# A change to a kernel

A Trainium2 kernel in raw Bass. Each change is traced through the code before it is run; then its result is given, and at the end why.

## The inputs

From the reference program:

~~~python
D_MODEL = 1024
BATCH = 1
SEQ = 256
DEPTH = 2
CHUNK = 64
Q_BLOCK = 128
N_A_LAYERS = DEPTH // 2
N_B_LAYERS = DEPTH - N_A_LAYERS
SSM_GROUP = 16
SSM_GROUPS = D_MODEL // SSM_GROUP
SSM_STATE = 64
DT_MIN = 0.001
DT_MAX = 0.1
N_HEADS = 16
QK_NOPE_DIM = 64
QK_ROPE_DIM = 32
V_HEAD_DIM = 64
Q_LORA_RANK = 256
KV_LORA_RANK = 256
ROPE_THETA = 10000.0
ATTN_SCALE = 1.0 / math.sqrt(QK_NOPE_DIM + QK_ROPE_DIM)
D_FF = ((8 * D_MODEL + 3 * 256 - 1) // (3 * 256)) * 256
EPS = 1e-6
DEPTH_2 = 1
N_META = 16
BLOCK_Q = 128
META_PAD = BLOCK_Q - N_META
ATTN_HEADS = 8
HEAD_DIM = 64
ATTN_WIDTH = ATTN_HEADS * HEAD_DIM
CONV_GROUPS = 8
CONV_WIDTH = 512
CONV_K = 3
D_FF_2 = 2816
NORM_EPS = 1e-6
IN_SPLITS = (ATTN_WIDTH, ATTN_WIDTH, ATTN_WIDTH, ATTN_HEADS,
             CONV_WIDTH, CONV_WIDTH, CONV_WIDTH, D_MODEL, D_MODEL)
IN_COLS = ATTN_WIDTH * 3 + ATTN_HEADS + CONV_WIDTH * 3 + D_MODEL * 2
_drawn_inputs = setup_inputs
def setup_inputs(seed=0):
    out = dict(first_inputs(seed))
    for name, value in second_inputs(seed + 1).items():
        if name != "x":
            out[name + "_2"] = value
    return out
def setup_inputs(seed=0):
    import zlib
    import numpy as np
    out = dict(_drawn_inputs(seed))
    spreads = {}
    factors = {'norm1_g': 8.0,
     'norm2_g': 4.294,
     's5_lam_re': 200.0,
     's5_log_dt': 2.708,
     's5_b_re': 3.537,
     's5_b_im': 3.44,
     's5_c_re': 3.438,
     's5_c_im': 3.49,
     's5_b_glu': 8.0,
     'kv_ada_b': 6.524,
     'kv_norm_g': 8.0,
     'kv_a_norm_g': 8.0,
     'k_nope_norm_g': 8.0,
     'k_rope_norm_g': 8.0,
     'mla_q_norm_g': 8.0,
     'mla_q_nope_norm_g': 8.0,
     'mla_q_rope_norm_g': 8.0,
     'b_forget_2': 95.088,
     'g_ffn2_post_2': 16.714,
     'meta_tokens_2': 6.545,
     'g_ffn1_pre_2': 8.0,
     'g_ffn1_post_2': 8.0,
     'g_mix_pre_2': 4.634,
     'g_mix_post_2': 7.512,
     'g_ffn2_pre_2': 3.071}
    for name, (base, spread) in spreads.items():
        noise = np.random.default_rng([zlib.crc32(name.encode()), seed]).standard_normal(out[name].shape)
        drawn = base * np.exp(spread * noise) if base else spread * noise
        out[name] = __import__('jax').numpy.asarray(drawn.astype(out[name].dtype))
    for name, factor in factors.items():
        out[name] = (out[name] * factor).astype(out[name].dtype)
    return out
~~~

## The kernel

This version passes the check below. Parts that the changes do not touch are left out, as marked.

~~~python
import math
import numpy as np
import concourse.bass as bass
from concourse import mybir
from contextlib import ExitStack
D = 1024
SEQ = 256
NMETA = 16
TALL = SEQ + NMETA
F = 2816
P = 128
KT = D // P
FT = F // P
# ... lines 14 to 17 left out
GROUPS, GCH, NST = 64, 16, 64
PAIRS = GROUPS // 2
CW = 512
CHUNK = 4
NCH = SEQ // CHUNK
# ... lines 23 to 38 left out
DOWN_K = (0, 6, 12, 17, 22)
ADA_FRONT = 10
ADA_FFN0 = (10, 11, 24, 25, 26, 27, 12, 13, 14, 15)
ADA_MLA = (16, 17, 18, 19, 20, 21, 22, 23)
C_ID, C_ONE1024, C_T, C_INV, C_EPS, C_HPI, C_ONE, C_SEL, C_HALF = 0, 128, 256, 320, 321, 322, 323, 324, 325
C_LATE = C_ONE256 = 336
C_BLK, C_ROT, C_TRI, C_MASK, C_END = 464, 592, 720, 1136, 1520
# ... lines 46 to 56 left out
    for q, (at, keys) in enumerate(QT2):
# ... lines 58 to 80 left out
def build(nc, A, out):
    fp32, i32, f32r = mybir.dt.float32, mybir.dt.int32, mybir.dt.float32r
    ALU, ACT, AX = mybir.AluOpType, mybir.ActivationFunctionType, mybir.AxisListType
    MUL, ADD, SUB = ALU.mult, ALU.add, ALU.subtract
    ctx = ExitStack()
    with ctx:
# ... lines 87 to 92 left out
        CN = sb("CN", [P, C_END])
# ... lines 94 to 102 left out
        CACT = sb("CACT", [P, KT])
# ... lines 104 to 113 left out
        PARTS = sb("PARTS", [P, ARENA_F], f32r)
        PS = ctx.enter_context(nc.psum_tensor("PS", [P, 8, 512], fp32))
        def arena(at, *shape, area=ARENA):
            n = 1
            for s in shape:
                n *= s
            v = area[:, at:at + n]
            if len(shape) == 2:
                v = v.rearrange("p (a b) -> p a b", b=shape[1])
            if len(shape) == 3:
                v = v.rearrange("p (a b c) -> p a b c", b=shape[1], c=shape[2])
            return v, at + n
        WH, at = arena(0, SLOTS, KT * 256, area=PARTS)
        S5_AT = at
        SDH, _ = arena(0, HEADS1, 2 * SEQ)
        HL, at = arena(at, KT, TALL, area=PARTS)
        LAYER_AT = at
        BTF, _ = arena(0, CHUNK * 2, KT * P)
        CRAW, _ = arena(3 * 2 * KT * P, 2, KT, P)
        BRAW, at = arena(S5_AT, 2, PAIRS, GCH)
        BTMP, at = arena(at, 2, PAIRS, GCH)
        CTF, at = arena(LAYER_AT, CHUNK * 2, KT * P)
        KW_AT = at
        KWF, at = arena(KW_AT, CHUNK, KT * P)
        BDK, at = arena(KW_AT, 2, 2 * PAIRS * 32)
        COS, at = arena(at, 4, KT, NCH)
        SIN, at = arena(at, 4, KT, NCH)
        RMUL, at = arena(at, PAIRS, NCH)
        CTMP, _ = arena(at - 3 * 4 * KT * NCH, 4, PAIRS, GCH)
        WORK, at = arena(at, 4, 512)
        BPOW, _ = arena(at - 4 * 512, 4, PAIRS, GCH)
        LAM, at = arena(at, 8, PAIRS)
        POW, at = arena(at, 2 * CHUNK, PAIRS)
        WPOW, at = arena(at, 2 * CHUNK, PAIRS)
        PTMP, at = arena(at, 4, 64)
        R4, at = arena(at, 2, PAIRS)
        ROWS_AT = ARENA_F - 2 * 512
        assert at <= ROWS_AT, at
        ROWS, _ = arena(ROWS_AT, 2, 512)
# ... lines 153 to 155 left out
        WORK0, _ = arena(S5_AT, 4, 512)
# ... lines 157 to 162 left out
        QH, at = arena(LAYER_AT, HEADS1, SEQ)
        KH, at = arena(at, HEADS1, SEQ)
        VT, at = arena(at, 2, HEADS1 * VDIM)
        HK, at = arena(at, KT, SEQ)
        OAH, _ = arena(at - KT * SEQ, KT, SEQ, area=PARTS)
        OAL, at = arena(at, KT, SEQ, area=PARTS)
        CKV, at = arena(at, 2, SEQ)
        QA, at = arena(at, 2, SEQ)
        KR, at = arena(at, 3, SEQ)
        COSQ, at = arena(at, SEQ)
        SINQ, at = arena(at, SEQ)
        SQH, at = arena(at, 2, 2 * SEQ)
        ROT, at = arena(at, 2 * SEQ)
        SM1, at = arena(at, 3, 3 * P)
        PT1, at = arena(at, 2, 3 * P)
        POSF, at = arena(at, 2, SEQ)
        assert at <= ROWS_AT
        POSI, at = arena(at, SEQ)
        assert at <= ROWS_AT
        POSI = POSI.bitcast(i32)
        YB, at = arena(LAYER_AT, KT, TALL)
        MIX_AT = at
        HIDH, at = arena(at, FT, TALL, area=PARTS)
# ... lines 186 to 194 stand in the diff
        HIDHP, HIDLP = (h.rearrange("p (j two) t -> p j two t", two=2) for h in (HIDH, HIDL))
        at = MIX_AT
        Q2, at = arena(at, 4, SEQ)
        K2, at = arena(at, 4, TALL)
        V2, at = arena(at, 3, HEADS2 * DH2)
        CB, at = arena(at, 4, SEQ)
        CC, at = arena(at, 4, TCONV)
        CU, at = arena(at, 4, TCONV)
        GAT, at = arena(at, 2 * KT, SEQ)
        FROW, at = arena(at, 6, TALL)
        FQ, at = arena(at, 2, HEADS2)
        FB, at = arena(at, HEADS2, 416)
        SM2, at = arena(at, 3, 416)
        PT2, at = arena(at, 2, 640)
        CBH, at = arena(at, 4, SEQ, area=PARTS)
        CBL, at = arena(at, 4, SEQ, area=PARTS)
        assert at <= ARENA_F, at
        O2H, _ = arena(LAYER_AT, 4, SEQ, area=PARTS)
        O2L, _ = arena(LAYER_AT + 4 * SEQ, 4, SEQ, area=PARTS)
# ... lines 214 to 219 left out
        eps, hpi, one = CN[:, C_EPS:C_EPS + 1], CN[:, C_HPI:C_HPI + 1], CN[:, C_ONE:C_ONE + 1]
# ... lines 221 to 227 left out
        UNITS = []
        AT = {}
# ... lines 230 to 238 left out
        FFN = {}
# ... lines 240 to 270 left out
        def down_unit(d):
            return (DOWN_K[d % 4 + 1] - DOWN_K[d % 4]) * 256
        def width(u):
            _, a, b = UNITS[u]
            if _ != "ffn":
# ... lines 276 to 278 left out
        def parts(u, kts, cols):
            return [w[:, u % SLOTS, 0:kts * cols].rearrange("p (k c) -> p k c", c=cols) for w in (WH, WL)]
        def slot(u, kts, cols):
            return RING[:, u % SLOTS, 0:kts * cols].rearrange("p (k c) -> p k c", c=cols)
# ... lines 283 to 290 stand in the diff
            rope_sin rope_ang meta_ready qk_copied v2_copied f_act f_dve f_ready fb_ready fq_ready fb_copied fq_copied
            gelu_hi w_hi w_lo norm_hi hid_hi hid_lo o_hi post_scaled q_cos mix_sum mix_hi conv_raw conv_hi o2_hi s2_ready s2_sb s2_max s2_exp s2_prob pt2_ready pt2_copied o2_ready o2_copied
            c_copied u_ready conv_ready gate_ready ya_ready mix_ready mix_part out_tr out_copied stored
            gate_scaled up_read shift_hi rc_ready rc_copied f_scaled gat_scaled yg_ready xo_ready xo_copied yo_ready row_std
            dve_step act_step pool_step""".split()
        ada_loaded = [sem(f"ada_loaded{h}") for h in range(2)]
        S = {n: sem(n) for n in names}
        R_INIT, R_GLU, R_FFN0, R_WO, R_FFN1, R_Y2, R_X2, R_YM, R_XM, R_Y3, R_X3 = range(11)
        NORM_IN = [R_INIT, R_GLU, R_FFN0, R_WO, R_FFN1, R_Y2, R_X2, R_YM, R_XM, R_Y3]
        STAT_BANK = [5, 4, 0, 7, 7, 0, 7, 4, 7, 4]
        N_TOK = [SEQ] * 4 + [TALL] * 3 + [SEQ] * 3
        FFN_TOK = [SEQ, SEQ, TALL, SEQ]
        FFNS = ["ffn0", "ffn1", "ffn2", "ffn3"]
        FFN_H = [1, 3, 4, 6]
        FFN_OUT = [R_FFN0, R_FFN1, R_Y2, R_Y3]
        MT = FT // 2
        ADA_SHIFT1, ADA_SCALE1, ADA_GATE1, ADA_SHIFT2, ADA_SCALE2, ADA_GATE2 = range(0, 48, 8)
# ... lines 308 to 312 left out
        ADA_LAST = ADA_FRONT + len(ADA_FFN0)
        def ada_unit(s):
            if s < ADA_FRONT:
                return 2 * s
            n = 2 * (s - ADA_LAST)
            return AT["ada_gap"] + n if n < 4 else AT["ada_late"] + n - 4
        KEYS = ((NMETA, P), (NMETA + P, P), (0, NMETA))
# ... lines 320 to 323 left out
        T_CH = CN[:, C_T:C_T + NCH].unsqueeze(1).broadcast_to([P, PAIRS, NCH])
# ... lines 325 to 328 left out
        def _(sp):
            def take(u, dst, src, iteration=None, per=4):
                if u >= SLOTS:
                    sp.wait_ge(S["unit_done"], u - SLOTS + 1 if iteration is None
                               else iteration * per + (u - SLOTS + 1))
                sp.dma_start(dst, src).then_inc(w_loaded[u % SLOTS], 16)
# ... lines 335 to 347 stand in the diff
                    sp.dma_start(CN[:, C_LATE:], A["consts"][:, C_LATE:]).then_inc(S["late_loaded"], 16)
                if u == SLOTS:
                    sp.wait_ge(S["vrow_zero"], 1)
                    for name, rows in VROWS:
                        src = A[name]
                        flat = src.rearrange(" ".join("abc"[:len(src.shape)]) + " -> (" + " ".join("abc"[:len(src.shape)]) + ")") \
                            if len(src.shape) > 1 else src
                        flat = flat.rearrange("(r c) -> r c", c=P)
                        at = VAT[name]
                        sp.dma_start(VROW[at % P:at % P + rows, at // P, :], flat).then_inc(S["vrow_loaded"], 16)
                    for at, parts in ((VAT["q96"], ("mla_q_nope_norm_g", "mla_q_rope_norm_g")),
                                      (VAT["k96"], ("k_nope_norm_g", "k_rope_norm_g"))):
                        for name, c0, n in zip(parts, (0, NOPE), (NOPE, ROPE)):
                            src = A[name] if len(A[name].shape) == 2 else A[name].unsqueeze(0)
                            sp.dma_start(VROW[at % P:at % P + 1, 1, c0:c0 + n], src).then_inc(S["vrow_loaded"], 16)
                view, kts, cols = UNITS[u]
                if view != "ffn":
                    take(u, slot(u, kts, cols), view)
                    u += 1
                    continue
                gate, g0, up, up0, down = FFN[kts]
                gate, up, down = (w.rearrange("p k (n c) -> p k n c", c=256) for w in (gate, up, down))
                def pair(j, q, i):
                    take(u + 2 * q, slot(u + 2 * q, KT, 256), gate[:, :, j + g0, :], i)
                    take(u + 2 * q + 1, slot(u + 2 * q + 1, KT, 256), up[:, :, j + up0, :], i)
                if kts == "ffn0":
                    for j in range(2):
# ... lines 375 to 391 stand in the diff
                        take(u + d, slot(u + d, k1 - k0, 256), down[:, k0:k1, i * 2 + d // 4, :], i, 8)
                u += 16
            for b in range(4):
                a, c = b // 2, b % 2 * 512
                sp.wait_ge(S["out_copied"], b + 1)
                sp.dma_start(out[0, a * P:(a + 1) * P, c:c + 512], OUTT[:, a, c:c + 512]).then_inc(S["stored"], 16)
            sp.wait_ge(S["stored"], 64)
        @block.gpsimd
        def _(pool):
# ... lines 401 to 410 left out
            def link(ins):
                steps[0] += 1
                ins.then_inc(S["pool_step"], 1)
                pool.wait_ge(S["pool_step"], steps[0])
            pool.wait_ge(S["b_loaded"], 32)
            pool.wait_ge(S["lam_pow"], 1)
            nc.gpsimd.tensor_tensor(RMUL[:, :, :], T_CH, LAM[:, 3, :].unsqueeze(2).broadcast_to([P, PAIRS, NCH]), MUL)\
                .then_inc(S["turn_low"], 1)
            for k in range(CHUNK):
                a_re, a_im = (POW[:, i * CHUNK + k, :].unsqueeze(2).broadcast_to([P, PAIRS, GCH]) for i in range(2))
                if k >= 1:
                    pool.wait_ge(S["b_pow"], 2 * k)
                if k >= 2:
                    pool.wait_ge(S["bd_exp"], k - 1)
                for i, (a, b, op) in enumerate(((0, 1, SUB), (1, 0, ADD))):
# ... lines 426 to 428 left out
                    nc.gpsimd.tensor_tensor(dst, dst, BTMP[:, i, :, :], op).then_inc(S["b_pow"], 1)
            pool.wait_ge(S["turn_cos"], 1)
# ... lines 431 to 442 left out
                nc.gpsimd.tensor_tensor(pc[:, :, 1, :], pc[:, :, 1, :], ps[:, :, 0, :], ADD).then_inc(S["s_done"], 1)
# ... lines 444 to 455 left out
        def _(act):
            steps = [0]
            def link(ins):
                steps[0] += 1
                ins.then_inc(S["act_step"], 1)
                act.wait_ge(S["act_step"], steps[0])
# ... lines 462 to 468 left out
            def std(n):
                T = N_TOK[n]
# ... lines 471 to 486 left out
            def shift(n, col):
                for m in range(KT):
                    act.wait_ge(S["norm_scaled"], KT * SCALED[n] + m + 1)
                    nc.scalar.activation(H[:, m, 0:SEQ], H[:, m, 0:SEQ], ACT.Identity,
                                         bias=MOD[:, col + m:col + m + 1]).then_inc(S["h_ready"], 1)
            def high(n, col=None):
                T = N_TOK[n]
                for m in range(KT):
                    act.wait_ge(S["norm_scaled"], KT * SCALED[n] + m + 1)
# ... lines 496 to 501 left out
            def w_high(u, i=None, at=None):
                n = 16 * (u // SLOTS + 1)
                act.wait_ge(w_loaded[u % SLOTS], n if i is None else i * 16 + n)
                w = width(u if at is None else at)
                nc.scalar.copy(WH[:, u % SLOTS, 0:w], RING[:, u % SLOTS, 0:w]).then_inc(S["w_hi"], 1)
# ... lines 507 to 509 left out
            def silu_ffn(f):
                T, u0, base = FFN_TOK[f], AT[FFNS[f]], MT * f
                def pair(j, p, q, i=None):
                    if f == 0:
                        act.wait_ge(S["unit_done"], j * 2 + (u0 + 2))
                        if not (isinstance(j, int) and j < 2):
                            act.wait_ge(S["hid_lo"], j + (base - 1))
                        ins = nc.scalar.activation(SG[:, p, :, 0:T], PS[:, 4 * p:4 * p + 2, 0:T], ACT.Silu)
                    else:
                        act.wait_ge(S["gate_scaled"], j + (base - MT + 1))
                        if f == 1:
                            for t in range(2):
                                ins = nc.scalar.activation(SG[:, p, t, 0:T], SG[:, p, t, 0:T], ACT.Silu, bias=GB[:, p, t:t + 1])
                        else:
                            ins = nc.scalar.activation(SG[:, p, :, 0:T], SG[:, p, :, 0:T], ACT.Silu)
                    ins.then_inc(S["silu_ready"], 1)
# ... lines 526 to 540 stand in the diff
                pair(0, 0, 0)
                pair(1, 1, 1)
                with act.Fori(1, 4) as i:
                    pair(i * 2, 0, 0, i)
                    pair(i * 2 + 1, 1, 1, i)
                for j in range(8, MT):
                    pair(j, j % 2, j)
                for d in range(4, 16):
                    w_high(u0 + 2 * MT + d)
# ... lines 550 to 553 left out
                    if f == 3 and d == 10:
                        for b in range(4):
                            act.wait_ge(S["xo_ready"], b + 1)
                            nc.scalar.copy(OUTT[:, b // 2, (b % 2) * 512:(b % 2) * 512 + 512], PS[:, b, :]).then_inc(S["xo_copied"], 1)
# ... lines 558 to 575 left out
            act.wait_ge(S["cact_ready"], 1)
            nc.scalar.activation(CACT[:, :], PS[:, 4, 0:KT], ACT.Silu).then_inc(S["cexp_ready"], 1)
            act.wait_ge(S["xt_ready"], 4)
# ... lines 579 to 600 stand in the diff
                for i, sign in enumerate((1.0, -1.0)):
                    for g in range(2):
                        rows = slice(64 * g, 64 * g + 64)
                        src = PS[rows, 2 * i:2 * i + 2, :].rearrange("p b (q g c) -> p (b q) g c", g=2, c=GCH)[:, :, g, :]
                        ins = nc.scalar.activation(CRE[rows, i, :, :], src, ACT.Copy, scale=sign)
                ins.then_inc(S["ct_used"], 1)
            def b_blocks(k):
                if k is None:
                    act.wait_ge(S["b_loaded"], 32)
                elif k >= 2:
                    act.wait_ge(S["bt_ready"], 2 * k - 2)
                for i in range(2):
                    if k is not None:
                        act.wait_ge(S["b_pow"], 2 * k + i + 1)
                    src = (BRAW if k is None else BPOW[:, 2 * (k % 2):2 * (k % 2) + 2, :, :])[:, i, :, :]
# ... lines 616 to 618 left out
                ins.then_inc(S["bd_zero" if k is None else "bd_exp"], 1)
            def c_blocks(k):
                act.wait_ge(S["c_pow"], k + 1)
# ... lines 622 to 625 left out
                ins.then_inc(S["ct_exp"], 1)
            def bt_out(k):
                for i in range(2):
                    act.wait_ge(S["bt_ready"], 2 * k + i + 1)
                    src = PS[:, 2 * i:2 * i + 2, :].rearrange("p b (k n) -> p (b k) n", n=P)
                    nc.scalar.copy(BT4[k][i], src).then_inc(S["bt_used"], 1)
            def k_out(d):
                act.wait_ge(S["k_ready"], d + 1)
                nc.scalar.copy(KW4[d], PS[:, 5:7, :].rearrange("p b (k c) -> p (b k) c", c=P)).then_inc(S["k_used"], 1)
            def gelu(kt):
                act.wait_ge(S["y_ready"], kt + 1)
                nc.scalar.activation(SQ[:, kt, 0:SEQ], PS[:, 5 + kt % 2, 0:SEQ], ACT.Gelu_apprx_tanh).then_inc(S["gelu_read"], 1)
                act.wait_ge(S["gelu_read"], kt + 1)
                nc.scalar.copy(HH[:, kt, 0:SEQ], SQ[:, kt, 0:SEQ]).then_inc(S["gelu_hi"], 1)
# ... lines 640 to 846 left out
        def _(dve):
            steps = [0]
            def link(ins):
                steps[0] += 1
                ins.then_inc(S["dve_step"], 1)
                dve.wait_ge(S["dve_step"], steps[0])
            V = nc.vector
            def rstd(n):
                dve.wait_ge(S["norm_std"], n + 1)
# ... lines 856 to 860 left out
            def low(n, gains, col=None):
                rstd(n)
                x, T = x_of(n), N_TOK[n]
                for m in range(KT + 2):
                    if m < KT:
                        V.scalar_tensor_tensor(SQ[:, m, 0:T], x[:, m, :], gains[:, m:m + 1], RSTD[:, 0:T], MUL, MUL)\
                            .then_inc(S["norm_scaled"], 1)
                    if m >= 2:
# ... lines 869 to 875 left out
                        ins.then_inc(S["h_ready"], 1)
            def rest(n, gains, m0, m1):
                x, T = x_of(n), N_TOK[n]
                for m in range(m0, m1):
                    dve.wait_ge(S["norm_hi"], KT * IN_PARTS[n] + m + 1)
                    V.scalar_tensor_tensor(HL[:, m, 0:T], x[:, m, :], gains[:, m:m + 1], HH[:, m, 0:T].bitcast(fp32), MUL, SUB)\
                        .then_inc(S["h_ready"], 1)
            def gains(name):
                return VEC[:, VAT[name]:VAT[name] + KT]
            def w_low(u, i=None, at=None):
                n = SPLIT_AT[u] + 1
                dve.wait_ge(S["w_hi"], n if i is None else i * 4 + n)
                w = width(u if at is None else at)
                V.tensor_tensor(WL[:, u % SLOTS, 0:w], RING[:, u % SLOTS, 0:w], WH[:, u % SLOTS, 0:w].bitcast(fp32), SUB)\
                    .then_inc(S["w_lo"], 1)
# ... lines 891 to 901 stand in the diff
                        up = SQ[:, 2 * p:2 * p + 2, 0:T]
                        dve.wait_ge(S["unit_done"], j * 2 + (u0 + 1))
                        if f == 1:
                            V.tensor_copy(GB[:, p, 0:2], PS[:, 4 * p:4 * p + 2, T])
                        V.tensor_tensor(SG[:, p, :, 0:T], PS[:, 4 * p:4 * p + 2, 0:T], by_token, MUL).then_inc(S["gate_scaled"], 1)
                        dve.wait_ge(S["unit_done"], j * 2 + (u0 + 2))
# ... lines 908 to 911 left out
                        dve.wait_ge(S["up_read"], j + (base - MT + 1))
                        if f == 1:
                            for t in range(2):
                                ins = V.scalar_tensor_tensor(SG[:, p, t, 0:T], up[:, t, :], GB[:, p, 2 + t:3 + t], SG[:, p, t, 0:T], ADD, MUL)
# ... lines 916 to 920 left out
                    V.tensor_tensor(HIDLP[:, j, :, 0:T], SG[:, p, :, 0:T], HIDHP[:, j, :, 0:T].bitcast(fp32), SUB)\
                        .then_inc(S["hid_lo"], 1)
# ... lines 923 to 933 left out
                for j in range(8, MT):
                    pair(j, j % 2, j)
            def down_used(f, gate_col=None, following=None):
                u0 = AT[FFNS[f]] + 2 * MT
                for m in range(KT):
                    if m % 2 == 0:
                        c = m // 2
                        if c < 3:
                            for d in range(4 * c + 4, 4 * c + 7):
# ... lines 943 to 948 stand in the diff
                    if gate_col is None:
                        V.tensor_copy(YB[:, m, 0:T], y).then_inc(S["res_ready"], 1)
                        if f == 3:
                            V.tensor_scalar(H[:, m, 0:T], y, GH[:, 2, m:m + 1], None, MUL).then_inc(S["yg_ready"], 1)
                    else:
                        V.scalar_tensor_tensor(X[:, m, NMETA:], y, MOD[:, gate_col + m:gate_col + m + 1],
                                               X[:, m, NMETA:], MUL, ADD).then_inc(S["res_ready"], 1)
                    if f == 1 and m % 2:
                        rest(4, gains("g_ffn1_pre_2"), m - 1, m + 1)
                    if m % 2 and m < KT - 1:
                        w_low(u0 + 4 * (m // 2) + 7)
            posts = [0]
            def post(n, k, following, following_gains):
# ... lines 962 to 964 left out
                for m in range(KT + 2):
# ... lines 966 to 968 left out
                    if 1 <= m <= KT:
                        dve.wait_ge(S["post_scaled"], posts[0] * KT + m)
                        V.tensor_tensor(x[:, m - 1, :], x[:, m - 1, :], y[:, m - 1, :], ADD).then_inc(S["res_ready"], 1)
# ... lines 972 to 1009 left out
                V.tensor_copy(X[:, 2 * b:2 * b + 2, NMETA:], PS[:, b, :].rearrange("p (m t) -> p m t", m=2)).then_inc(S["res_ready"], 2)
            def modulation(c0, c1, raw=None):
                link(V.tensor_tensor(MOD[:, c0:c1], PS[:, 7, c0:c1] if raw is None else raw, VEC[:, c0:c1], ADD))
# ... lines 1013 to 1046 left out
            V.tensor_copy(X[:, :, 0:NMETA], PS[:, 6, 0:KT * NMETA].rearrange("p (m t) -> p m t", m=KT)).then_inc(S["meta_used"], 1)
# ... lines 1048 to 1061 left out
                V.tensor_tensor(t[2], t[2], t[3], SUB).then_inc(S["c_pow"], 1)
# ... lines 1063 to 1083 left out
            V.tensor_scalar(f, f, 0.5, -0.5, ALU.min, ALU.max).then_inc(S["turn_cos"], 1)
# ... lines 1085 to 1094 left out
            def scan(kt):
# ... lines 1096 to 1102 left out
                ins.then_inc(S["scan_ready"], 1)
                dve.wait_ge(S["scan_ready"], kt + 1)
# ... lines 1105 to 1107 left out
                ins.then_inc(S["z_ready"], 1)
            dve.wait_ge(S["b_pow"], 2 * CHUNK)
            for kt in range(4):
                turned_in(kt)
            dve.wait_ge(S["k_ready"], 1)
# ... lines 1113 to 1115 left out
            ins.then_inc(S["k_used"], 1)
# ... lines 1117 to 1128 left out
            dve.wait_ge(S["ada_cols"], ADA_FRONT)
            modulation(16, 4 * ADA_FRONT)
# ... lines 1131 to 1134 left out
            for m in range(KT):
# ... lines 1136 to 1138 left out
                V.scalar_tensor_tensor(X[:, m, NMETA:], v, MOD[:, ADA_GATE1 + m:ADA_GATE1 + m + 1], X[:, m, NMETA:], MUL, ADD)\
                    .then_inc(S["res_ready"], 1)
                if m in (1, 3):
                    w_lows("ffn0", m // 2)
# ... lines 1143 to 1154 stand in the diff
            R = slice(NOPE, QK1)
            dve.wait_ge(S["pos_loaded"], 16)
            link(V.tensor_copy(POSF[R, 0, :], POSI[R, :]))
            link(V.tensor_scalar(POSF[R, 0, :], POSF[R, 0, :], CN[R, C_INV:C_INV + 1], None, MUL))
            link(V.tensor_scalar(POSF[R, 1, :], POSF[R, 0, :], 1.0 / TWO_PI, MAGIC, MUL, ADD))
            link(V.tensor_scalar(POSF[R, 1, :], POSF[R, 1, :], MAGIC, None, SUB))
            for c in (C1, C2, C3):
                link(V.scalar_tensor_tensor(POSF[R, 0, :], POSF[R, 1, :], -c, POSF[R, 0, :], MUL, ADD))
# ... lines 1163 to 1175 left out
            dve.wait_ge(S["ada_cols"], ADA_LAST + 2)
# ... lines 1177 to 1195 left out
            for s in range(18):
                if s < 16:
                    rows, v, _ = pair_of(s)
# ... lines 1199 to 1395 left out
                V.tensor_copy(YB[:, m, 0:SEQ], PS[:, m % 4, 0:SEQ]).then_inc(S["res_ready"], 1)
# ... lines 1397 to 1410 left out
        def _(pe):
            def mm(o, lhsT, rhs, start, stop):
                return nc.tensor.matmul(o, lhsT, rhs, start=start, stop=stop)
            def loaded(u, i=None):
                n = 16 * (u // SLOTS + 1)
                pe.wait_ge(w_loaded[u % SLOTS], n if i is None else i * 16 + n)
            def stat(n):
                T = N_TOK[n]
                for m in range(KT):
                    pe.wait_ge(S["norm_sq"], KT * n + m + 1)
                    ins = mm(PS[:, STAT_BANK[n], 0:T], ones1024, SQ[:, m, 0:T], m == 0, m == KT - 1)
                ins.then_inc(S["norm_stat"], 1)
            def linear(u, banks, src, T, first=None, k0=0):
                loaded(u)
                _, kts, cols = UNITS[u]
# ... lines 1426 to 1431 left out
                ins.then_inc(S["unit_done"], 1)
            def split(u, i=None, per=4):
                n = SPLIT_AT[u] + 1
                pe.wait_ge(S["w_lo"], n if i is None else i * per + n)
            def mm3(o, w, x, start, stop):
                (wh, wl), (xh, xl) = w, x
                mm(o, wl, xh, start, False)
                mm(o, wh, xh, False, False)
                return mm(o, wh, xl, False, stop)
            def linear3(u, banks, src, T, first=None):
                split(u)
                _, kts, cols = UNITS[u]
                w = parts(u, kts, cols)
                for t, b in enumerate(banks):
                    for k in range(kts):
                        if first is not None and t == 0:
                            pe.wait_ge(S[first[0]], first[1] + k + 1)
                        ins = mm3(PS[:, b, 0:T] if isinstance(b, int) else b, [v[:, k, t * P:(t + 1) * P] for v in w],
# ... lines 1450 to 1489 stand in the diff
                w = [parts(v, KT, 256) for v in (u, u + 1)]
                for k in range(KT):
                    pe.wait_ge(S["h_ready"], first + k + 1)
                    for side in sides:
                        for t in range(2):
                            ins = mm3(PS[:, 2 * side + t, 0:T], [v[:, k, t * P:(t + 1) * P] for v in w[side]],
                                      [v[:, k, 0:T] for v in src], k == 0, k == KT - 1)
                        if k == KT - 1:
                            ins.then_inc(S["unit_done"], 1)
            def ffn(f):
                T, u0, hb = FFN_TOK[f], AT[FFNS[f]], MT * f
                TM = T + 2 if f == 1 else T
                def gate_up(j, q, p, i=None, first=None):
                    if not (isinstance(j, int) and j < 2):
                        if f == 0:
# ... lines 1505 to 1520 stand in the diff
                        for t in range(2):
                            for k in range(KT):
                                if first is not None and side == 0 and t == 0:
                                    pe.wait_ge(S["h_ready"], first + k + 1)
                                ins = mm3(PS[:, 4 * p + 2 * side + t, 0:TM], [v[:, k, t * P:(t + 1) * P] for v in w],
                                          [v[:, k, 0:TM] for v in (HH, HL)], k == 0, k == KT - 1)
                        ins.then_inc(S["unit_done"], 1)
                if f == 0:
                    gate_up(0, 0, 0, first=KT * FFN_H[f])
                else:
                    if f == 1:
                        pe.wait_ge(S["res_ready"], KT * R_WO + 6)
# ... lines 1533 to 1539 left out
                if f == 0:
                    for j in range(2, MT):
                        gate_up(j, j, j % 2)
                else:
                    with pe.Fori(1, MT // 2) as i:
                        gate_up(i * 2, 0, 0, i)
                        gate_up(i * 2 + 1, 1, 1, i)
                    gate_up(MT - 1, MT - 1, 0)
# ... lines 1548 to 1555 stand in the diff
                    w = parts(u, k1 - k0, 256)
                    for t in range(2):
                        for k in range(k0, k1):
# ... lines 1559 to 1564 stand in the diff
                            pe.wait_ge(S["res_ready"], KT * FFN_OUT[f] + 2 * c - 2)
                            pe.wait_ge(S["yg_ready"], 2 * c - 2)
                        for h in range(4):
                            if c == 0 and h == 3:
                                pe.wait_ge(S["hid_lo"], hb + MT)
                            if c == 3 and h == 2:
                                token_major(0, 6)
                            down(c, None, h)
# ... lines 1573 to 1576 left out
                                    ins = nc.tensor.transpose(PS[:, b, m * P:(m + 1) * P], X[:, 4 * (b % 2) + m, t0:t0 + P], ident)
                                ins.then_inc(S["xo_ready"], 1)
                    token_major(6, 8)
                    return
# ... lines 1581 to 1588 stand in the diff
                            down(c, i, h)
            def token_major(m0, m1):
                pe.wait_ge(S["xo_copied"], 4)
# ... lines 1592 to 1598 left out
                for m in range(m0, m1):
                    pe.wait_ge(S["norm_sq"], KT * 9 + m + 1)
                    for a in range(2):
                        ins = mm(PS[:, STAT_BANK[9] + a, SEQ:SEQ + 1], SQ[:, m, a * P:(a + 1) * P], ones1024[:, 0:1], m == 0, m == KT - 1)
                if m1 == KT:
                    ins.then_inc(S["norm_stat"], 1)
# ... lines 1605 to 1608 left out
            for m in range(KT):
# ... lines 1610 to 1612 left out
                if m % 2:
                    ins.then_inc(S["xt_ready"], 1)
# ... lines 1615 to 1639 left out
            def bt_of(k):
                for i in range(2):
# ... lines 1642 to 1646 left out
                    for kt in range(KT):
                        src = BDK[:, k % 2, (i * KT + kt) * P:(i * KT + kt + 1) * P]
# ... lines 1649 to 1673 left out
            def taps(d):
# ... lines 1675 to 1684 left out
                for kt in range(KT):
                    for i in range(2):
                        for q in range(4):
                            rows = slice(32 * q, 32 * q + 32)
                            c0 = kt % 4 * P + 32 * q
# ... lines 1690 to 1750 left out
            def project(s):
# ... lines 1752 to 1756 left out
                cols, per, rows, src = (1024, 128, NOPE, CKV) if kv else (768, QK1, QK1, QA)
# ... lines 1758 to 1760 left out
                for j in range(2):
                    c0 = (2 * i + j) * per
# ... lines 1763 to 1890 left out
            def turn(g):
# ... lines 1892 to 1894 left out
                for kt, qt, bank, c0 in ((0, 0, 2, 0), (0, 1, 2, P), (1, 1, 2, 2 * P), (2, 0, 3, 0), (2, 1, 3, P)):
                    k0, keys = KEYS[kt]
# ... lines 1897 to 1973 left out
~~~

## The check

Each version is built for the chip and then run in the instruction-level simulator with its race detector on. The run must end, and the outputs must be finite and agree with the reference within bounds. A version can fail by a data race, a semaphore race, a deadlock, NaN or inf, wrong values, a read of memory that it has not written, or a refusal by the build. The simulator fills memory that was never written with NaN and refuses most reads of bytes that still belong to an earlier tile.

## Change 1, to the kernel above

~~~diff
--- before.py
+++ after.py
@@ -186,9 +186,7 @@
         HIDL, at = arena(at, FT, TALL, area=PARTS)
         AD_AT = ROWS_AT - 2 * KT * 256
         assert at <= AD_AT
-        ADW, _ = arena(AD_AT, 2, KT * 256)
-        MODR, at = arena(at, 4 * len(ADA_FFN0))
-        assert at <= AD_AT
+        ADW, _ = arena(AD_AT, KT, 512)
         OUTT, _ = arena(AD_AT, 2, D)
         GB = SMALL[:, 40:48].rearrange("p (a b) -> p a b", a=2)
         RC = SMALL[:, 48:52]
@@ -283,8 +281,8 @@
         w_loaded = [sem(f"w_loaded{s}") for s in range(SLOTS)]
         names = """unit_done rope_used const_loaded x_loaded meta_loaded vrow_zero vrow_loaded c_loaded s5_loaded b_loaded cm_loaded pos_loaded bf_loaded
             tr_ready tr_used lam_ready lam_used bt_ready bt_used ct_ready ct_used bd_zero cact_ready late_loaded cexp_ready lrow_dve lrow_act
-            lam_pow b_pow c_pow ct_exp bd_exp k_ready k_used r_ready turn_low s_done gelu_read ada_rows
-            mod_raw scan_ready z_ready meta_used row_copied ada_cols turn_sin turn_cos xt_ready res_ready norm_sq norm_stat norm_std norm_scaled h_ready
+            lam_pow b_pow c_pow ct_exp bd_exp k_ready k_used r_ready turn_low s_done gelu_read ada_sum
+            scan_ready z_ready meta_used row_copied ada_cols turn_sin turn_cos xt_ready res_ready norm_sq norm_stat norm_std norm_scaled h_ready
             ada_used bu_ready prod_ready v_ready y_ready gelu_ready sig_ready
             silu_ready hid_ready kv_sq kv_stat kv_std kv_norm kr_rot kr_done hp_proj hp_sq hp_stat hp_ln hp_raw hp_std hp_scaled hp_rot hp_done
             v_copied hk_scaled hk_ready s_ready s_sb smax_ready exp_ready prob_ready pt_ready pt_copied o_ready o_copied
@@ -335,13 +333,11 @@
             sp.dma_start(CN[:, 0:C_LATE], A["consts"][:, 0:C_LATE]).then_inc(S["const_loaded"], 16)
             sp.dma_start(XIN[:, :, :], A["x"][0].rearrange("(a p) c -> p a c", p=P)).then_inc(S["x_loaded"], 16)
             def ada_load(n):
-                s = ADA_FFN0[n]
+                s, h = ADA_FFN0[n // 2], n % 2
                 w, at = (ADA0, s) if s < 12 else (ADA1, s - 12) if s < 24 else (ADA_KV, s - 24)
-                if n >= 1:
-                    sp.wait_ge(S["ada_rows"], n)
-                for h in range(2):
-                    sp.dma_start(ADW[:, h, :].rearrange("p (k c) -> p k c", c=256), w[:, :, at * 512 + h * 256:at * 512 + (h + 1) * 256])\
-                        .then_inc(ada_loaded[h], 16)
+                if n >= 2:
+                    sp.wait_ge(S["ada_sum"], n - 1)
+                sp.dma_start(ADW[:, 4 * h:4 * h + 4, :], w[:, 4 * h:4 * h + 4, at * 512:(at + 1) * 512]).then_inc(ada_loaded[h], 16)
             u = 0
             while u < len(UNITS):
                 if u == 2:
@@ -375,17 +371,26 @@
                         pair(j, j, None)
                     sp.wait_ge(S["y_ready"], KT)
                     ada_load(0)
+                    ada_load(1)
                     for j in range(MT):
                         if j + 2 < MT:
                             pair(j + 2, j + 2, None)
-                        if j + 1 < len(ADA_FFN0):
-                            ada_load(j + 1)
+                        if j + 3 < MT:
+                            ada_load(j + 2)
                 else:
                     with sp.Fori(0, MT // 2) as i:
                         for q in range(2):
                             pair(i * 2 + q, q, i)
                     pair(MT - 1, MT - 1, None)
                 u += 2 * MT
+                if kts == "ffn0":
+                    for d in range(16):
+                        k0, k1 = DOWN_K[d % 4], DOWN_K[d % 4 + 1]
+                        take(u + d, slot(u + d, k1 - k0, 256), down[:, k0:k1, d // 4, :])
+                        if d in (0, 1, 5, 7, 9, 11, 13, 14, 15):
+                            ada_load(MT + (0, 1, 5, 7, 9, 11, 13, 14, 15).index(d))
+                    u += 16
+                    continue
                 with sp.Fori(0, 2) as i:
                     for d in range(8):
                         k0, k1 = DOWN_K[d % 4], DOWN_K[d % 4 + 1]
@@ -526,15 +531,10 @@
                     w_high(u0 + 2 * q + 4, i)
                     act.wait_ge(S["hid_ready"], j + (base + 1))
                     nc.scalar.copy(HIDHP[:, j, :, 0:T], SG[:, p, :, 0:T]).then_inc(S["hid_hi"], 1)
-                    if f == 0 and j < len(ADA_FFN0):
-                        row_copy(ADA_FRONT + j)
                     w_high(u0 + 2 * q + 5, i)
                 if f == 0:
                     for j in range(MT):
                         pair(j, j % 2, j)
-                    n = len(ADA_FFN0)
-                    act.wait_ge(S["ada_cols"], ADA_FRONT + n)
-                    nc.scalar.copy(MODR[:, 4 * n - 4:4 * n], PS[:, 6, 0:4]).then_inc(S["mod_raw"], 1)
                     for d in range(4, 16):
                         w_high(u0 + 2 * MT + d)
                     return
@@ -579,22 +579,10 @@
             squares(0)
             half = [CN[:, C_HALF + g:C_HALF + g + 1] for g in range(2)]
             def row_copy(s):
-                if s < ADA_FRONT or s >= ADA_LAST:
-                    act.wait_ge(S["unit_done"], ada_unit(s) + 2)
-                else:
-                    act.wait_ge(S["ada_rows"], s - ADA_FRONT + 1)
+                act.wait_ge(S["unit_done"], ada_unit(s) + 2)
                 if s >= 2:
                     act.wait_ge(S["ada_cols"], s - 1)
-                if ADA_FRONT <= s < ADA_FRONT + len(ADA_FFN0):
-                    n = s - ADA_FRONT
-                    b = 4 * ((n + 1) % 2) + 2
-                    if n >= 1:
-                        act.wait_ge(S["ada_cols"], s)
-                        nc.scalar.copy(MODR[:, 4 * n - 4:4 * n], PS[:, b, 0:4])
-                    src = PS[:, b:b + 2, SEQ:]
-                else:
-                    src = PS[:, 4 if s < ADA_FRONT else 7, :].rearrange("p (h c) -> p h c", h=2)
-                nc.scalar.copy(ROWS[:, s % 2, :].rearrange("p (h c) -> p h c", h=2), src).then_inc(S["row_copied"], 1)
+                nc.scalar.copy(ROWS[:, s % 2, :], PS[:, 4 if s < ADA_FRONT else 7, :]).then_inc(S["row_copied"], 1)
             def c_compact():
                 act.wait_ge(S["meta_used"], 1)
                 act.wait_ge(S["ct_ready"], 1)
@@ -891,11 +879,28 @@
             def w_lows(label, *which):
                 for n in which:
                     w_low(AT[label] + n)
+            def ada_sum(n):
+                s, h = n // 2, n % 2
+                acc = ROWS[:, s % 2, :]
+                dve.wait_ge(ada_loaded[h], 16 * (s + 1))
+                if h == 0 and s >= 2:
+                    dve.wait_ge(S["ada_cols"], ADA_FRONT + s - 1)
+                if h == 1:
+                    dve.wait_ge(S["ada_sum"], n)
+                for k in range(4 * h, 4 * h + 4):
+                    if k == 0:
+                        ins = V.tensor_scalar(acc, ADW[:, k, :], CACT[:, k:k + 1], None, MUL)
+                    else:
+                        ins = V.scalar_tensor_tensor(acc, ADW[:, k, :], CACT[:, k:k + 1], acc, MUL, ADD)
+                    if k % 4 < 3:
+                        link(ins)
+                ins.then_inc(S["ada_sum"], 1)
             def ffn(f):
                 T, u0, base = FFN_TOK[f], AT[FFNS[f]], MT * f
                 by_token = RSTD[:, 0:T].unsqueeze(1).broadcast_to([P, 2, T])
                 def pair(j, p, q, i=None):
                     if f == 0:
+                        ada_sum(j)
                         dve.wait_ge(S["silu_ready"], j + (base + 1))
                         ins = V.tensor_tensor(SG[:, p, :, 0:T], SG[:, p, :, 0:T], PS[:, 4 * p + 2:4 * p + 4, 0:T], MUL)
                     else:
@@ -943,6 +948,9 @@
                                 w_low(u0 + d)
                         elif following is not None:
                             w_lows(following, *((0, 1) if f == 2 else (0,)))
+                        if f == 0:
+                            for n in ((11, 12, 13), (14, 15), (16, 17), (18, 19))[c]:
+                                ada_sum(n)
                         dve.wait_ge(S["unit_done"], u0 + 4 * c + 4)
                     T = FFN_TOK[f]
                     y = PS[:, 4 + m % 4, 0:T]
@@ -1143,12 +1151,14 @@
             low(1, GS[:, 1, :], ADA_SHIFT2)
             w_lows("ffn0", 2, 3)
             ffn(0)
-            dve.wait_ge(S["mod_raw"], 1)
-            for c0, c1, at in ((40, 48, 0), (96, 112, 8), (48, 64, 24)):
-                modulation(c0, c1, MODR[:, at:at + c1 - c0])
+            dve.wait_ge(S["ada_cols"], ADA_FRONT + 5)
+            modulation(40, 48, PS[:, 2, SEQ:SEQ + 8])
+            down_used(0, ADA_GATE2)
+            dve.wait_ge(S["ada_cols"], ADA_LAST)
+            for c0, c1, at in ((96, 112, 8), (48, 64, 24)):
+                modulation(c0, c1, PS[:, 2, SEQ + at:SEQ + at + c1 - c0])
             gain(2, 48 + ADA_SCALE1, VAT["norm1_g"] + KT)
             link(gain(4, KV_SCALE, VAT["kv_norm_g"]))
-            down_used(0, ADA_GATE2)
             rstd(2)
             scaled(2, GS[:, 4, :], HK, "hk_scaled")
             scaled(2, GS[:, 2, :], H, "norm_scaled")
@@ -1450,40 +1460,36 @@
                                   [v[:, k, 0:T] for v in src], k == 0, k == kts - 1)
                 ins.then_inc(S["unit_done"], 1)
             def ada_rows(s):
-                n = s - ADA_FRONT
-                ring = s < ADA_FRONT or s >= ADA_LAST
                 if s >= 1:
-                    pe.wait_ge(S["row_copied"], s if ring else s - 1)
+                    pe.wait_ge(S["row_copied"], s if s < ADA_FRONT else s - len(ADA_FFN0))
                 for h in range(2):
-                    if ring:
-                        u = ada_unit(s) + h
-                        loaded(u)
-                        w = slot(u, KT, 256)
-                    else:
-                        pe.wait_ge(ada_loaded[h], 16 * (n + 1))
-                        w = ADW[:, h, :].rearrange("p (k c) -> p k c", c=256)
-                    b, c0 = (4 if s < ADA_FRONT else 7, h * 256) if ring else (4 * ((n + 1) % 2) + 2 + h, SEQ)
+                    u = ada_unit(s) + h
+                    loaded(u)
+                    w = slot(u, KT, 256)
+                    b, c0 = 4 if s < ADA_FRONT else 7, h * 256
                     for k in range(KT):
                         g = slice(32 * (k % 4), 32 * (k % 4) + 32)
                         ins = mm(PS[g, b, c0:c0 + 256], CACT[:, k:k + 1].broadcast_to([P, 32]), w[:, k, :], k < 4, k >= 4)
-                    if ring:
-                        ins.then_inc(S["unit_done"], 1)
-                    elif h == 1:
-                        ins.then_inc(S["ada_rows"], 1)
+                    ins.then_inc(S["unit_done"], 1)
             def ada_cols(s):
                 if s < ADA_FRONT:
                     b, at = 7, 4 * s
                 elif s < ADA_LAST:
-                    b, at = 4 * ((s - ADA_FRONT) % 2) + 2, 0
+                    b, at = 2, SEQ + 4 * (s - ADA_FRONT)
                 elif s < ADA_LAST + 2:
                     b, at = 6, 384 + 4 * (s - ADA_LAST)
                 else:
                     b, at = 2, 384 + 4 * (s - ADA_LAST - 2)
-                pe.wait_ge(S["row_copied"], s + 1)
+                from_sums = ADA_FRONT <= s < ADA_LAST
+                if from_sums:
+                    pe.wait_ge(S["ada_sum"], 2 * (s - ADA_FRONT) + 2)
+                else:
+                    pe.wait_ge(S["row_copied"], s + 1 if s < ADA_FRONT else s + 1 - len(ADA_FFN0))
                 if s >= 4:
                     pe.wait_ge(S["ada_used"], 1)
+                pick = one if from_sums else CN[:, C_SEL:C_SEL + 1]
                 for m in range(4):
-                    ins = mm(PS[:, b, at + m:at + m + 1], ROWS[:, s % 2, m * P:(m + 1) * P], CN[:, C_SEL:C_SEL + 1], True, True)
+                    ins = mm(PS[:, b, at + m:at + m + 1], ROWS[:, s % 2, m * P:(m + 1) * P], pick, True, True)
                 ins.then_inc(S["ada_cols"], 1)
             def outer(u, src, T, first, sides):
                 split(u + sides[-1])
@@ -1505,16 +1511,11 @@
                             pe.wait_ge(S["hid_ready"], j + (hb - 1))
                         else:
                             pe.wait_ge(S["up_read"], j + (hb - MT - 1))
-                    step = ADA_FRONT + q - 1 if f == 0 and q >= 1 else None
-                    if step is not None:
-                        ada_rows(step)
-                        if q >= 2:
-                            ada_cols(step - 1)
+                    if f == 0 and q >= 2 and q % 2 == 0:
+                        ada_cols(ADA_FRONT + q // 2 - 1)
                     for side in range(2):
                         u = u0 + 2 * q + side
                         split(u, i)
-                        if side == 1 and step is not None:
-                            pe.wait_ge(S["row_copied"], step + 1)
                         if f >= 1 and isinstance(j, int) and j == 1 and side == 1:
                             pe.wait_ge(S["norm_std"], FFN_NORM[f] + 1)
                         w = parts(u, KT, 256)
@@ -1548,8 +1549,6 @@
                 u0 += 2 * MT
                 pe.wait_ge(S["hid_ready"], hb + MT - 1)
                 pe.wait_ge(S["hid_lo"], hb + MT - 1)
-                if f == 0:
-                    ada_cols(ADA_FRONT + len(ADA_FFN0) - 1)
                 def down(c, i, h):
                     u, k0, k1 = u0 + 4 * c + h, DOWN_K[h], DOWN_K[h + 1]
                     split(u, i, 8)
@@ -1559,6 +1558,19 @@
                             ins = mm3(PS[:, 4 + 2 * (c % 2) + t, 0:T], [v[:, k - k0, t * P:(t + 1) * P] for v in w],
                                       [v[:, k, 0:T] for v in (HIDH, HIDL)], k == 0, k == FT - 1)
                     ins.then_inc(S["unit_done"], 1)
+                if f == 0:
+                    for c in range(4):
+                        if c >= 2:
+                            pe.wait_ge(S["res_ready"], KT * R_FFN0 + 2 * c - 2)
+                        for s in ((), (5, 6), (7,), (8,))[c]:
+                            ada_cols(ADA_FRONT + s)
+                        for h in range(4):
+                            if c == 0 and h == 3:
+                                pe.wait_ge(S["hid_lo"], hb + MT)
+                            if c == 3 and h == 3:
+                                ada_cols(ADA_FRONT + 9)
+                            down(c, None, h)
+                    return
                 if f == 3:
                     for c in range(4):
                         if c >= 2:
@@ -1581,8 +1593,6 @@
                 with pe.Fori(0, 2) as i:
                     for c in range(2):
                         pe.wait_ge(S["res_ready"], i * 4 + (KT * FFN_OUT[f] + 2 * c - 2))
-                        if f == 0 and c == 1:
-                            pe.wait_ge(S["mod_raw"], 1)
                         for h in range(4):
                             if c == 0 and h == 3:
                                 pe.wait_ge(S["hid_lo"], hb + MT)
~~~

### Trace

1. The diff, in its order.
 - Arena: `ADW` becomes [KT, 512] at the same `AD_AT`; `MODR` goes.
 - Semaphores: `ada_rows` and `mod_raw` go; `ada_sum` comes.
 - SP `ada_load(n)`: one half (k-tiles 4h..4h+3) of step n//2, into `ADW[:, 4h:4h+4]`, on `ada_loaded[n % 2]`, gated by `ada_sum`.
 - SP ffn0: loads 0 and 1, then some inside the `MT` loop, then more among the 16 now unrolled down units.
 - ACT: `row_copy` and `MODR` copies leave ffn0; `row_copy` is simplified.
 - DVE: new `ada_sum(n)` accumulating in `ROWS[:, s % 2]`; called in `pair` and in `down_used`.
 - DVE main: `modulation` now reads bank 2 from column `SEQ`.
 - PE: `ada_rows` is for ring steps only; `ada_cols` for the ffn0 steps goes to bank 2, columns SEQ+4n, with `one` as moving operand.
 - PE: `gate_up` calls `ada_cols` on even q; the down phase for f == 0 is unrolled.

2. Space of `ADW`. Before: 2 * 8 * 256 = 4096 words. After: 8 * 512 = 4096 words, from the same start. `OUTT` shares it, as before. Nothing grows.

3. Operands. `ada_sum` runs `tensor_scalar` and `scalar_tensor_tensor` on DVE with `CACT[:, k:k + 1]` as a per-partition scalar and SBUF tensors: legal. In `ada_cols`, the stationary operand is [128,128] of `ROWS` and `one` is [128,1], so each product is the sum over all 128 partitions. That matches a `ROWS` holding per-partition partial sums. `CACT` is written by ACT early, with `cexp_ready`; DVE's own earlier wait on `ada_cols` >= ADA_FRONT follows PE matmuls that read `CACT`, so it is ordered.

4. First trips of `ada_sum`. n=0: s=0, h=0, waits `ada_loaded[0]` >= 16, k=0..3 in a linked chain, then `ada_sum` = 1. n=1: waits `ada_loaded[1]` >= 16 and `ada_sum` >= 1, k=4..7, then `ada_sum` = 2. Could the write to `ROWS` hit PE's read of front row 8 or 9? DVE waited for `ada_cols` >= ADA_FRONT before `modulation(16, 4 * ADA_FRONT)`, so those reads are over. For s >= 2, `dve.wait_ge(S["ada_cols"], ADA_FRONT + s - 1)` means the columns of step s-2 are done. The two-row rotation holds.

5. Can PE supply those? At q=2 `gate_up` calls `ada_cols(10)`, waiting `ada_sum` >= 2, met by sums 0 and 1 in pairs 0 and 1. Sum 4 (pair 4) waits `ada_cols` >= 11: q=2 gives it. Sum 6 waits 12, from q=4. Sum 8 waits 13, from q=6. No cycle there.

6. Bank 2 as a store of columns. For p=0 the up side goes to banks 2 and 3, columns 0..255, and `ada_cols` writes 256 and up. Does a later start flag destroy stored columns? The Trainium skill's PSUM page states that the first-matmul flag clears only the written bits of the bank, not the data. The column matmuls are complete single groups, and they come before the up group of that q opens, so neither loses a sum. Against DVE reading bank 2 of pair j-2: PE waits `hid_ready` >= j+hb-1 first, and that line precedes `ada_cols`. Closed.

7. `modulation(40, 48, PS[:, 2, SEQ:SEQ + 8])` waits `ada_cols` >= 15, which is s=0..4; the last is at q=10. PE's next bank-2 writes are q=10's up group, which DVE's pair 10 consumes before, and then `ada_cols(15)` in c=1, which waits `ada_sum` >= 12. Sum 11 is issued by DVE in `down_used`, after the linked `modulation`. So no bank conflict here.

8. SP's loads, by hand. FT = 2816/128 = 22, so MT = 11. After `ada_load(0)` and `ada_load(1)`, the loop says `if j + 3 < MT: ada_load(j + 2)`. j=0: 3 < 11, load 2. j=4: load 6. j=7: 10 < 11, load 9. j=8: 11 < 11 is false, and j=9, 10 also. So the loop gives 2..9.

9. The down units. `if d in (0, 1, 5, 7, 9, 11, 13, 14, 15): ada_load(MT + ....index(d))` gives index 0..8, hence 11, 12, ..., 19. Is load 10 issued elsewhere? The diff prints the complete ffn0 branch and the definition of `ada_load`, and shows no other call. The set issued is 0..9 and 11..19, nineteen loads for the twenty sums that step 1 calls for.

10. Does another load stand in? `ada_sum(10)` has s=5, h=0 and waits `ada_loaded[0]` >= 96. Even loads 0, 2, 4, 6, 8 give 5 * 16 = 80. The next even load is 12, at d=1, and `ada_load(12)` first does `sp.wait_ge(S["ada_sum"], 11)`. Only ten increments exist after sums 0..9; the eleventh is sum 10's own. Load 11 at d=0 waits `ada_sum` >= 10, is met, and raises only `ada_loaded[1]`.

11. The reach of the stall. DVE stands in `ada_sum(10)`: `pair` calls `ada_sum(j)` and j runs to 10 for eleven pairs (the f == 0 loop on DVE is left out, but ACT and PE both run to MT - 1). SP stands in `ada_load(12)` with the queue behind it. If that hidden loop stopped earlier, sum 11 would still wait for `ada_sum` >= 11, so the count still could not pass. `ada_sum` has no other writer in the printed lines. PE then waits for `hid_ready` and ACT for DVE. The order of events is fixed on every schedule.

12. Before that point, is a race met? SP's rewriting of half h for n >= 2 waits `ada_sum` >= n-1, so sum n-2, the last reader of that half, is done. The ring's `unit_done` waits carry on with `take`. No earlier fault shows.

13. Weighing. Layout, banks and row rotation close; the load numbering skips 10 and makes SP and DVE wait on each other with certainty, at the end of the first FFN's gate/up phase. The forecast is a deadlock.

Verdict before the run: it deadlocks (chance of passing: 3 in 100).

### Result

The version deadlocked.

~~~text
DeadlockException: Deadlock detected!
simulate(): machine quiescent with 60 timeline(s) still parked — deadlock:
  core 0 I-1216: parked on SemWait { wait: SyncWait { sync_type: semaphore, id: 100, ant_name: Some("w_loaded0"), wait_mode: sem_ge_imm, wait_value: Some(208), wait_reg: None }, receive_overhead_ns: 8 }
  core 0 I-190: parked on SemWait { wait: SyncWait { sync_type: semaphore, id: 144, ant_name: Some("ada_sum"), wait_mode: sem_ge_imm, wait_value: Some(11), wait_reg: None }, receive_overhead_ns: 0 }
[cut]
~~~

## Trying a fix

Steps 8 to 11 found the message's fault: load 10 is never issued, and `ada_sum` >= 11 is SP's wait in `ada_load(12)`. The `w_loaded0` >= 208 timeline is a second waiter; the list is cut. The same numbering has another slip: `ada_load(13)` at d=5 waits `ada_sum` >= 12, while DVE runs `w_low` for d=6 before sum 11.

~~~diff
--- before.py
+++ after.py
@@ -376,5 +376,5 @@
                         if j + 2 < MT:
                             pair(j + 2, j + 2, None)
-                        if j + 3 < MT:
+                        if j + 2 < MT:
                             ada_load(j + 2)
                 else:
@@ -388,6 +388,6 @@
                         k0, k1 = DOWN_K[d % 4], DOWN_K[d % 4 + 1]
                         take(u + d, slot(u + d, k1 - k0, 256), down[:, k0:k1, d // 4, :])
-                        if d in (0, 1, 5, 7, 9, 11, 13, 14, 15):
-                            ada_load(MT + (0, 1, 5, 7, 9, 11, 13, 14, 15).index(d))
+                        if d in (0, 1, 6, 7, 9, 11, 13, 14, 15):
+                            ada_load(MT + (0, 1, 6, 7, 9, 11, 13, 14, 15).index(d))
                     u += 16
                     continue
~~~

The MT loop now issues loads 2 to 10, load 10 at j=8 after sum 8, and the down units 11 to 19. Load 13 follows `take` of d=6, so DVE can reach sum 11, and precedes d=8, whose slot likely depends on `ada_cols` for steps 5 and 6. Loads 14 to 19 also trace forward without a cycle. The remaining risk is a bank 2 conflict with left-out lines once the columns are read late. Chance of passing: 83 in 100.

The patched version passed the check.

The run confirms that the two edits together end the deadlock; neither was run alone, and the patched version was not run on a chip. The patch cures the fault: `ADW` halves, the sums on DVE and the order of the other loads stay, and nothing of the change is given up. That load 13 at d=5 would hang rests on the trace of the code. The bank 2 conflict feared in the forecast did not show.

## Why change 1 failed

The rule comes from the code: a wait needs a count that its issued increments can reach, and a queue must not wait on work that needs an entry standing later in that same queue. The old code kept both: it issued the first of the ten whole steps before the loop and the other nine under `if j + 1 < len(ADA_FFN0)`, and no load stood among the down units. The change split the twenty half loads over two lists. A chip would hang likewise, as the unsatisfiable waits of the Trainium skill's page on debugging hangs describe; not run there.

The trace in hindsight. Steps 8 to 10 decided it. Step 9 miscites: "the twenty sums that step 1 calls for". Step 1 gives no count; the twenty are sums 0 to 10 in `pair` and 11 to 19 in `down_used`. The trace never ran the down units past load 12, so it missed the second cycle at load 13, which the patched version does not have. Step 11 rested on the left-out DVE loop for j up to 10; the result fits it, but does not print the sum at which DVE stood. Its "PE then waits for `hid_ready` and ACT for DVE" is wrong: PE's wait for `hid_ready` >= `hb + MT - 1` asks for 10, which pairs 0 to 9 give, so PE goes on into the down units, and ACT in pair 10 reaches `w_high(u0 + 2 * q + 4, i)`, a wait on `w_loaded` for the unit d = 2 that SP takes only after load 12, before its own wait for `hid_ready`.

To carry over. When a load schedule is split between a loop and a list of later positions, list every index issued and match it to the consumers; then check that no load's wait needs a sum that stands behind a unit the same queue takes later.
